# A change to a kernel

A Trainium2 kernel in Tile. Each change is traced through the code before it is run; then its result is given, and at the end why.

## The inputs

From the reference program:

~~~python
D_MODEL = 1024
BATCH = 1
SEQ = 1024
DEPTH = 1
ATTN_HEADS = 8
ATTN_KV_HEADS = 2
ATTN_HEAD_DIM = 64
ATTN_GROUP = ATTN_HEADS // ATTN_KV_HEADS
WINDOW = 128
ATTN_BLOCK = WINDOW
ATTN_Q_WIDTH = ATTN_HEADS * ATTN_HEAD_DIM
ATTN_KV_WIDTH = ATTN_KV_HEADS * ATTN_HEAD_DIM
MLSTM_HEADS = 4
MLSTM_QK_DIM = 64
MLSTM_V_DIM = 128
MLSTM_QK_WIDTH = MLSTM_HEADS * MLSTM_QK_DIM
MLSTM_V_WIDTH = MLSTM_HEADS * MLSTM_V_DIM
MLSTM_CHUNK = 128
CONV_WIDTH = 4
D_FF = -(-(8 * D_MODEL) // (3 * 256)) * 256
NORM_EPS = 1e-6
SPLIT_SIZES = (ATTN_Q_WIDTH, ATTN_KV_WIDTH, ATTN_KV_WIDTH,
               2 * MLSTM_QK_WIDTH, MLSTM_V_WIDTH,
               MLSTM_V_WIDTH, MLSTM_HEADS, MLSTM_HEADS,
               D_MODEL, D_MODEL)
IN_WIDTH = sum(SPLIT_SIZES)
kernel_name = "hybrid_swa_sink_alibi_mlstm_gated_swiglu"
_drawn_inputs = setup_inputs
def setup_inputs(seed: int = 0) -> dict:
    key = jax.random.key(seed)
    ks = jax.random.split(key, 20)
    f32 = jnp.float32
    def nrm(k, shape, scale):
        return jax.random.normal(k, shape, f32) * scale
    return {
        "x": nrm(ks[0], (BATCH, SEQ, D_MODEL), 1.0),
        "norm1_g": 1.0 + nrm(ks[1], (DEPTH, D_MODEL), 0.02),
        "w_in": nrm(ks[2], (DEPTH, D_MODEL, IN_WIDTH), D_MODEL ** -0.5),
        "conv_w": nrm(ks[3], (DEPTH, CONV_WIDTH, 2 * MLSTM_QK_WIDTH), CONV_WIDTH ** -0.5),
        "conv_b": nrm(ks[4], (DEPTH, 2 * MLSTM_QK_WIDTH), 0.01),
        "i_bias": nrm(ks[5], (DEPTH, MLSTM_HEADS), 0.1),
        "f_bias": jnp.linspace(3.0, 6.0, MLSTM_HEADS, dtype=f32)[None, :] + nrm(ks[6], (DEPTH, MLSTM_HEADS), 0.1),
        "mlstm_norm_g": 1.0 + nrm(ks[7], (DEPTH, MLSTM_V_WIDTH), 0.02),
        "attn_sinks": nrm(ks[8], (DEPTH, ATTN_HEADS), 0.5),
        "w_attn_branch": nrm(ks[9], (DEPTH, ATTN_Q_WIDTH, D_MODEL), ATTN_Q_WIDTH ** -0.5),
        "w_mlstm_branch": nrm(ks[10], (DEPTH, MLSTM_V_WIDTH, D_MODEL), MLSTM_V_WIDTH ** -0.5),
        "w_out": nrm(ks[11], (DEPTH, D_MODEL, D_MODEL), D_MODEL ** -0.5),
        "norm2_g": 1.0 + nrm(ks[12], (DEPTH, D_MODEL), 0.02),
        "w_ffn_gate": nrm(ks[13], (DEPTH, D_MODEL, D_FF), D_MODEL ** -0.5),
        "w_ffn_up": nrm(ks[14], (DEPTH, D_MODEL, D_FF), D_MODEL ** -0.5),
        "w_ffn_down": nrm(ks[15], (DEPTH, D_FF, D_MODEL), D_FF ** -0.5),
        "final_norm_g": 1.0 + nrm(ks[16], (D_MODEL,), 0.02),
    }
def setup_inputs(seed=0):
    import zlib
    import numpy as np
    out = dict(_drawn_inputs(seed))
    spreads = {}
    factors = {'norm1_g': 3.939,
     'conv_b': 30.729,
     'i_bias': 64.0,
     'mlstm_norm_g': 8.0,
     'attn_sinks': 32.361,
     'norm2_g': 4.062,
     'final_norm_g': 8.167}
    for name, (base, spread) in spreads.items():
        noise = np.random.default_rng([zlib.crc32(name.encode()), seed]).standard_normal(out[name].shape)
        drawn = base * np.exp(spread * noise) if base else spread * noise
        out[name] = __import__('jax').numpy.asarray(drawn.astype(out[name].dtype))
    for name, factor in factors.items():
        out[name] = (out[name] * factor).astype(out[name].dtype)
    return out
~~~

## The kernel

This version passes the check below. Parts that the changes do not touch are left out, as marked.

~~~python
from contextlib import ExitStack
import numpy as np
import concourse.bass as bass
import concourse.tile as tile
from concourse import mybir
from concourse._compat import with_exitstack
F32 = mybir.dt.float32
F32R = mybir.dt.float32r
AF = mybir.ActivationFunctionType
ALU = mybir.AluOpType
PSUM = bass.MemoryType.PSUM
P = 128
S = 1024
D = 1024
FF = 2816
KD = D // P
NF = FF // P
NT = S // P
HALF = 512
EPS = 1e-6
BIG = 3.0e38
# ... lines 22 to 31 stand in the diff
    wk = ctx.enter_context(tc.tile_pool(name="wk", bufs=3))
    sm = ctx.enter_context(tc.tile_pool(name="sm", bufs=2))
    dr = ctx.enter_context(tc.tile_pool(name="dr", bufs=1, space=bass.MemoryType.DRAM))
    pm = ctx.enter_context(tc.tile_pool(name="pm", bufs=3, space=PSUM))
    ph_a = ExitStack()
    pa = ph_a.enter_context(tc.tile_pool(name="pa", bufs=2, space=PSUM))
    ph_0 = ExitStack()
    p0 = ph_0.enter_context(tc.tile_pool(name="p0", bufs=6))
    def blk(name, dtype=F32, n=1024):
        return sb.tile([P, n], dtype, name=name, tag="blk", bufs=NB)
    def work(name, dtype=F32):
        return wk.tile([P, HALF], dtype, name=name, tag="wk", bufs=3)
    def mm_ps():
        return pm.tile([P, HALF], F32, name="mm", tag="mm", bufs=3)
    def sc_ps():
        return pa.tile([P, HALF], F32, name="sc", tag="sc", bufs=2)
    def tp_ps():
        return pa.tile([P, HALF], F32, name="tp", tag="tp", bufs=2)
    def po_ps():
        return pa.tile([P, HALF], F32, name="po", tag="po", bufs=1)
    lo_eng = [V]
    def split(hi, lo, src, eng=V):
        A.activation(hi, src, AF.Copy)
        eng.tensor_tensor(lo, src, hi.bitcast(F32), ALU.subtract)
    def weights(src, nk, w=P):
        return weights_split(weights_load(src, nk * w), nk, w)
    def weights_load(src, n):
        raw = wp.tile([P, n], F32, name="wraw", tag="wraw", bufs=2)
        nc.sync.dma_start(out=raw, in_=src)
        return raw
    def weights_split(raw, nk, w=P, parts_at=None):
# ... lines 63 to 65 left out
        def part(c):
            hi = wp.tile([P, per * w], F32R, name="whi", tag="whi", bufs=5)
            lo = wp.tile([P, per * w], F32R, name="wlo", tag="wlo", bufs=5)
            split(hi, lo, raw[:, c:c + per * w], lo_eng[0])
            parts.append((hi, lo))
        for c in range(0, n, per * w):
            part(c) if parts_at is None else parts_at.append(lambda c=c: part(c))
        def at(k):
            hi, lo = parts[k // per]
# ... lines 75 to 77 left out
    def product(ps, terms, between=None):
# ... lines 79 to 85 left out
    def hs(h):
        return slice(h * HALF, (h + 1) * HALF)
    def proj(wt, act, nk, h, ps=None, between=None):
        ps = mm_ps() if ps is None else ps
        product(ps, [wt(k) + act(k, h) for k in range(nk)], between)
        return ps
    def pv2(b):
        return b.rearrange("p (h t) -> p h t", h=2)
    prm = cp.tile([P, C_END], F32, name="prm")
# ... lines 95 to 99 left out
    idn = cp.tile([P, P], F32, name="idn")
# ... lines 101 to 103 left out
    Rt = cp.tile([P, S], F32, name="Rt")
    rstd1 = cp.tile([P, NT], F32, name="rstd1")
    def rstd_of(dst, ss, n, nt):
        V.tensor_scalar(dst[:, :nt], ss, 1.0 / n, EPS, ALU.mult, ALU.add)
        G.tensor_tensor(dst[:, :nt], dst[:, :nt], nhalf[:, :nt], ALU.pow)
    def rows_of(dst, rs, c0, ps):
        for t in range(4):
            T.matmul(ps[:, t * P:(t + 1) * P], rs[:, c0 + t:c0 + t + 1].to_broadcast([P, P]), idn, start=True, stop=True)
        A.activation(dst, ps, AF.Copy)
# ... lines 113 to 115 left out
    for _ in range(6):
        T.matmul(warm, ones_r, ones_r[:, 0:1].to_broadcast([P, HALF]), start=True, stop=True)
    u, wq = [], [None] * 4
    xrs = [p0.tile([P, S], F32, name="xr", tag="x", bufs=6) for k in range(4)]
    wr = [wp.tile([P, 1024], F32, name="wraw", tag="wraw", bufs=2) for i in range(2)]
# ... lines 121 to 133 left out
    todo = [[], []]
    for i in range(2):
        wq[i] = weights_split(wr[i], KD, parts_at=todo[i])
    for k in range(KD):
        xr = xrs[k]
        h_, l_ = blk("uh", F32R), blk("ul", F32R)
# ... lines 140 to 148 left out
        if k + 4 < KD:
            xr = p0.tile([P, S], F32, name="xr", tag="x", bufs=6)
# ... lines 151 to 157 left out
    for t in range(NT):
        x_ = p0.tile([P, S], F32, name="xt", tag="x", bufs=6)
# ... lines 160 to 171 left out
    for i in range(4):
        wt = wq[i] or weights(w_fm[i], KD)
# ... lines 174 to 186 left out
    wt = weights(w_fm[4], KD)
    khl = [[blk("kh", F32R), blk("kl", F32R)] for g in range(2)]
    for h in range(2):
        ps = proj(wt, u_, KD, h)
# ... lines 191 to 199 left out
    wt = weights(w_fm[5], KD)
# ... lines 201 to 203 left out
        ps = proj(wt, u_, KD, h)
        A.activation(vT[:, hs(h)], ps, AF.Copy)
    def v_tokens(h):
        pt = tp_ps()
# ... lines 208 to 224 left out
    pA = ph_a1.enter_context(tc.tile_pool(name="pA", bufs=2))
    o = [[None, None], [None, None]]
    st_a = {}
    def attn_a(n, g):
        half, pos = n // 4, (n % 4) * P
# ... lines 230 to 235 left out
        for p in range(2):
            src, d = pv2(qT[half][p])[rows, :, pos:pos + P], slice(2 * p, 2 * p + 2)
            A.activation(qs[rows, d], src, AF.Copy)
            G.tensor_tensor(qs[rest, d], src, qs[rows, d].bitcast(F32), ALU.subtract)
        for p in range(2):
# ... lines 241 to 246 left out
            for i in range(2):
                hh = 2 * p + i
# ... lines 249 to 251 left out
        nm = sm.tile([P, 4], F32, name="nm")
# ... lines 253 to 256 left out
        for hh in range(4):
            A.activation(sv[:, hh, c0:256], sv[:, hh, c0:256], AF.Exp, bias=nm[:, hh:hh + 1], scale=1.0,
                         accum_out=den[:, hh:hh + 1])
# ... lines 260 to 262 left out
        for hh in range(4):
            G.tensor_scalar(sv[:, hh, c0:256], sv[:, hh, c0:256], den[:, hh:hh + 1], 1.0, ALU.mult, ALU.mult)
        st_a[n, g] = sv
    def attn_b(n, g):
        half, pos = n // 4, (n % 4) * P
# ... lines 268 to 274 left out
        for kb in range(k0, 2):
# ... lines 276 to 278 left out
            hi = pA.tile([P, HALF], F32R, name="pth", bufs=3)
            lo = pA.tile([P, HALF], F32R, name="ptl", bufs=3)
# ... lines 281 to 283 left out
    def attn_c(n, g):
        half, pos = n // 4, (n % 4) * P
# ... lines 286 to 299 left out
    def conv_items():
        for i in range(4):
            wt = weights(w_fm[6 + i], KD)
            cr = blk("cr")
            for h in range(2):
# ... lines 305 to 312 left out
                for j in range(2, -1, -1):
                    lag = 3 - j
                    z0 = lag if h == 0 else 0
                    dst = acc if j else res
                    if j == 0 and z0:
                        V.tensor_copy(res[:, 0:z0], acc[:, 0:z0])
                    V.scalar_tensor_tensor(dst[:, z0:], cr[:, h * HALF + z0 - lag:(h + 1) * HALF - lag], cw(j),
                                           acc[:, z0:], ALU.mult, ALU.add)
                yield
    gt = cp.tile([P, 64], F32, name="gt")
    vbv = []
    def mv_items():
        for grp in range(2):
            lo_eng[0] = V if grp else G
            ws_ = [weights(w_mv[grp, i], 4, 260) for i in range(2)]
            lo_eng[0] = G
            for t in range(NT):
                if grp == 0 and t % 2 == 0:
                    vbv.append(blk("vb", F32, NX).rearrange("p (c h v) -> p c h v", c=2, h=4))
                ps = mm_ps()
                ts = slice(t * P, (t + 1) * P)
                for k in range(KD):
                    wh, wl = ws_[k // 4](k % 4)
                    T.matmul(ps[:, 0:260], u[k][0][:, ts], wh, start=(k == 0), stop=False)
                    T.matmul(ps[:, 0:260], u[k][0][:, ts], wl, start=False, stop=False)
                    T.matmul(ps[:, 0:260], u[k][1][:, ts], wh, start=False, stop=(k == KD - 1))
                vd = vbv[t // 2][:, t % 2, grp * 2:grp * 2 + 2]
                A.activation(vd[:, :, 0:128], pv2(ps[:, 0:256]), AF.Copy, scale=rstd1[:, t:t + 1])
                V.tensor_scalar(vd[:, :, 128], ps[:, 0:2], 1.0, 1.0, ALU.max, ALU.min)
                V.tensor_scalar(gt[:, grp * 32 + t * 4:grp * 32 + t * 4 + 4], ps[:, 256:260], rstd1[:, t:t + 1], None, ALU.mult)
                yield
    def silu_qk():
        for i in range(4):
            for h in range(2):
                r = pv2(qk[i // 2][h])[:, i % 2]
                A.activation(r, r, AF.Silu, bias=prm[:, C_CB + i:C_CB + i + 1])
    def run(it, n=1):
        for _ in range(n):
            next(it, None)
    def gate(dst, wt, h, sigmoid=True):
        ps = proj(wt, u_, KD, h)
# ... lines 354 to 366 stand in the diff
    lo_eng[0] = G
    attn_a(*units[0])
    run(conv)
    v_tokens(1)
    for i in range(16):
        if i + 1 < 16:
            attn_a(*units[i + 1])
        run(conv) if i < 7 else run(mvi, 2) if i < 15 else run(gai)
        attn_b(*units[i])
        if i > 0:
            attn_c(*units[i - 1])
        if i == 8:
            silu_qk()
    r32 = slice(0, 32)
    V.tensor_copy(selr, prm[0:64, C_SEL:C_SEL + 8])
    nmub = cp.tile([64, HALF], F32R, name="nmub")
    nmu = cp.tile([32, P], F32, name="nmu")
    gtok = cp.tile([P, 160], F32, name="gtok")
    def gates():
        gv = work("gv").rearrange("p (a t) -> p a t", a=4)
        pg = sc_ps()
        for a in range(2):
            T.transpose(pg[r32, a * P:(a + 1) * P], gt[:, a * 32:(a + 1) * 32], idn)
        ip, f_, na, lf = (gv[r32, a, :] for a in range(4))
        V.tensor_scalar(ip, pg[r32, 0:P], prm[r32, C_IB:C_IB + 1], None, ALU.add)
        V.tensor_scalar(f_, pg[r32, P:2 * P], prm[r32, C_FB:C_FB + 1], None, ALU.add)
        V.scalar_tensor_tensor(na, f_, -1.0, f_, ALU.mult, ALU.min)
        A.activation(na, na, AF.Exp)
        A.activation(na, na, AF.Ln, bias=1.0)
        V.scalar_tensor_tensor(lf, f_, 0.0, na, ALU.min, ALU.subtract)
        yield
        gw = pA.tile([P, NX], F32, name="gw", tag="Y", bufs=2)[:, 0:1024].rearrange("p (a t) -> p a t", a=8)
        z, wi, enm, wst, mu, b_, cz = (gw[r32, a, :] for a in range(7))
        V.tensor_tensor_scan(b_, ones[r32, :], lf, 0.0, ALU.mult, ALU.add)
        V.tensor_tensor(z, ip, b_, ALU.subtract)
# ... lines 402 to 421 left out
        A.activation(wi, mu, AF.Exp, bias=mp, scale=-1.0)
        V.tensor_tensor(na, b_, mu, ALU.add)
        A.activation(enm, na, AF.Exp, scale=-1.0)
        A.activation(wst, z, AF.Exp, bias=nmu[:, P - 1:P], scale=1.0)
# ... lines 426 to 435 left out
        pt = sc_ps()
# ... lines 437 to 442 left out
    hT = [None] * 4
# ... lines 444 to 451 left out
    def ml_a(c):
        pw = mm_ps()
        T.matmul(pw, selr[:, c:c + 1].to_broadcast([64, P]), nmub, start=True, stop=True)
        x_ = pA.tile([P, NX], F32, name="wsw", tag="X", bufs=2)
# ... lines 456 to 476 left out
    def ml_b(c):
# ... lines 478 to 491 left out
        if c < NT - 1:
            Cn = pA.tile([P, 2, 129], F32, name="C", bufs=2)
            for p in range(2):
# ... lines 495 to 498 left out
                for i in range(2):
                    r = slice(i * 64, i * 64 + 64)
                    if Cc is None:
                        V.tensor_copy(Cn[r, p], pcv[r, i])
                    else:
                        V.scalar_tensor_tensor(Cn[r, p], Cc[r, p], col(c, tdec, 2 * p + i)[r], pcv[r, i], ALU.mult, ALU.add)
            C[0] = Cn
        for p in range(2):
            pn = mm_ps() if p else tp_ps()
            pnv = pv2(pn[:, 0:258])
            for i in range(2):
                T.matmul(pnv[:, i], sw[:, slot(2 * p + i)], vc[:, 2 * p + i], start=True, stop=True)
            if c == 0:
                V.tensor_copy(num[:, 2 * p:2 * p + 2], pnv)
            else:
                V.tensor_tensor(num[:, 2 * p:2 * p + 2], pnv, num[:, 2 * p:2 * p + 2], ALU.add)
        den = sm.tile([P, 4], F32, name="mden")
        V.scalar_tensor_tensor(den, num[:, :, 128], -1.0, num[:, :, 128], ALU.mult, ALU.max)
# ... lines 517 to 519 left out
        for h in range(4):
            A.activation(hn[:, h * P:(h + 1) * P], num[:, h, 0:128], AF.Square, scale=den[:, h:h + 1],
                         accum_out=ssq[:, h:h + 1])
        rstd_of(ssq, ssq, 128, 4)
        V.tensor_tensor(den, den, ssq, ALU.mult)
        for h in range(4):
            V.tensor_scalar(hn[:, h * P:(h + 1) * P], num[:, h, 0:128], den[:, h:h + 1], None, ALU.mult)
        st_m[c, 1] = hn
    def ml_c(c):
        hn = st_m.pop((c, 1))
        if c % 2 == 0:
            hT[c // 2] = blk("hT")
        ph = po_ps()
        for h in range(4):
            T.transpose(ph[:, h * P:(h + 1) * P], hn[:, h * P:(h + 1) * P], idn)
        A.activation(hT[c // 2].rearrange("p (h t) -> p h t", h=4)[:, :, (c % 2) * P:(c % 2 + 1) * P],
                     ph.rearrange("p (h t) -> p h t", h=4), AF.Copy)
    gates_ = gates()
# ... lines 538 to 547 stand in the diff
        if c + 1 < NT:
            ml_a(c + 1)
        ml_b(c)
# ... lines 551 to 709 stand in the diff
        if i == 6:
            s_(6, sums[n, 5], x11)
        elif i == 7:
            s_(7, x11, x21)
        elif i == 3:
            s_(3, x12, sums[n, 6])
        src = {1: x11, 2: x12, 4: x22}
        hi = wp.tile([P, HALF], F32R, name="whi", tag="whi", bufs=5)
        lo = wp.tile([P, HALF], F32R, name="wlo", tag="wlo", bufs=5)
        split(hi, lo, src[i] if i in src else sums[n, i])
        hl[n, i] = (hi, lo)
    def three(ps, xh, xl, zh, zl, start, stop, more):
        T.matmul(ps, xh, zh, start=start, stop=False, skip_group_check=more)
        T.matmul(ps, xh, zl, start=False, stop=False, skip_group_check=more)
# ... lines 724 to 733 stand in the diff
    def h_sums(p, h):
        x11, x21, x12, x22 = (h[k] for k in range(4))
        def s_(i, a, b, op, eng):
            t = half("hs", "hs", 3)
            eng.tensor_tensor(t, a, b, op)
            h_store(p, i, t)
            return t
        s_(7, x11, x21, ALU.subtract, G)
# ... lines 742 to 820 stand in the diff
    draw, dop, sT, dtm = {}, {}, {}, {}
    def t_at(p):
        if (p // 2) not in sT:
            sT[p // 2] = blk("sT")
        return halves(sT[p // 2])[p % 2]
    def dload(c):
        i, p = DORD[c // NP2], c % NP2
        t = blk("ld")
        draw[c] = t
        nc.sync.dma_start(out=t[:, 0:HALF], in_=hd_[i - 1, p])
        def ld(k, j, dst=None):
            dst = half("lz", "ev", 6) if dst is None else dst
            nc.sync.dma_start(out=dst, in_=w_dn[2 * p + k, :, hs(j)])
            return dst
        z = t[:, HALF:1024]
        if i in (1, 2, 3):
            ld(*{1: (0, 0), 2: (1, 0), 3: (1, 1)}[i], z)
        elif i == 5:
            dtm[c] = ld(0, 0), ld(0, 1)
        elif i == 7:
            dtm[c] = ld(1, 1), ld(0, 1)
        elif i == 6:
            dtm[c] = (ld(1, 1),)
        else:
            dtm[c] = (ld(1, 0),)
    def dprep(c):
        i, p = DORD[c // NP2], c % NP2
        t = draw.pop(c)
        z, tm = t[:, HALF:1024], dtm.pop(c, None)
        if i == 5:
            G.tensor_tensor(t_at(p), *tm, ALU.add)
            A.activation(z, t_at(p), AF.Copy)
        elif i == 6:
            G.tensor_tensor(t_at(p), tm[0], t_at(p), ALU.add)
            A.activation(z, t_at(p), AF.Copy)
        elif i == 7:
            G.tensor_tensor(z, *tm, ALU.add)
        elif i == 4:
            G.tensor_tensor(z, tm[0], t_at(p), ALU.add)
# ... lines 860 to 875 stand in the diff
    e, xo, ss3 = {}, {}, {}
    def load_x2(t):
        xo[t] = blk("xo")
        nc.sync.dma_start(out=xo[t], in_=x2d[t])
    def add_r(t, d, src):
        V.scalar_tensor_tensor(xo[t][:, hs(d)], src, rstd2[:, t:t + 1], xo[t][:, hs(d)], ALU.mult, ALU.add)
    def square(t, d):
        if t not in ss3:
            ss3[t] = sm.tile([P, 4], F32, name="ss3", bufs=4)
        A.activation(work("junk"), xo[t][:, hs(d)], AF.Square, scale=D ** -0.5, accum_out=ss3[t][:, d:d + 1])
    def finish(t):
        ss = ss3[t]
        rs = ss[:, 3:4]
        V.tensor_scalar(rs, ss[:, 0:1], ss[:, 1:2], EPS, ALU.add, ALU.add)
        G.tensor_tensor(rs, rs, nhalf[:, 0:1], ALU.pow)
        for d in range(2):
            x_ = xo[t][:, hs(d)]
            V.scalar_tensor_tensor(x_, x_, rs, g3[:, hs(d)], ALU.mult, ALU.mult)
            nc.sync.dma_start(out=out[0, t * P:(t + 1) * P, hs(d)], in_=x_)
    def evacuated(i, t, ps):
        if t == 0 and i in (1, 5, 3):
            e[i] = quarters("e")
        if i in (1, 5, 3):
            A.activation(e[i][t], ps, AF.Copy)
        elif i == 2:
            add_r(t, 0, ps)
            square(t, 0)
        elif i == 6:
            v, c12 = e[1][t], e[3][t]
            V.tensor_tensor(v, ps, v, ALU.add)
            V.tensor_tensor(c12, c12, v, ALU.subtract)
# ... lines 907 to 910 left out
        elif i == 7:
            w, c22 = e[1][t], e[5][t]
            V.tensor_tensor(w, ps, w, ALU.add)
# ... lines 914 to 921 left out
    for q, i in enumerate(DORD):
        more = i in (2, 3)
        if i in (1, 6, 4):
            b1 = [bank(0, t) for t in range(4)]
        elif i in (5, 7):
# ... lines 927 to 934 left out
        for p in range(NP2):
            c = q * NP2 + p
            if c + LD < NC_:
                dload(c + LD)
            if c + LP < NC_:
                dprep(c + LP)
            if p < NP2 - tail:
                for t in range(4):
                    dmm(bs[t], c, t, p == 0 and not more, p == NP2 - 1, more)
        for t in range(4):
            for p in range(NP2 - tail, NP2):
                dmm(bs[t], q * NP2 + p, t, False, p == NP2 - 1, more)
            evacuated(i, t, bs[t])
def _layout(i):
    f = np.float32
    a = {k: np.asarray(v) for k, v in i.items()}
    x = a["x"][0]
    xT = np.ascontiguousarray(x.T).reshape(KD, P, S)
    par = np.zeros((P, C_END), f)
    par[:, C_G1:C_G1 + 8] = a["norm1_g"][0].reshape(8, P).T
    par[:, C_G2:C_G2 + 8] = a["norm2_g"][0].reshape(8, P).T
    par[:, C_G3:C_G3 + 8] = a["final_norm_g"].reshape(8, P).T
    par[:, C_GM:C_GM + 4] = a["mlstm_norm_g"][0].reshape(4, P).T
    par[:, C_CW:C_CW + 16] = a["conv_w"][0].reshape(4, 4, P).transpose(2, 1, 0).reshape(P, 16)
    par[:, C_CB:C_CB + 4] = a["conv_b"][0].reshape(4, P).T
    par[:, C_SINK:C_SINK + 8] = a["attn_sinks"][0][None, :]
    par[0:32, C_IB] = np.tile(a["i_bias"][0], 8)
    par[0:32, C_FB] = np.tile(a["f_bias"][0], 8)
    r = np.arange(64) % 32
    par[0:64, C_SEL:C_SEL + 8] = r[:, None] // 4 == np.arange(8)[None, :]
    par[0:64, C_HM:C_HM + 4] = r[:, None] % 4 == np.array([0, 2, 1, 3])[None, :]
    causal = np.arange(P)[:, None] <= np.arange(P)[None, :]
    cst = np.concatenate([np.eye(P, dtype=f), np.where(causal, 0.0, -1.0e30).astype(f)], axis=1)
    dist = (np.arange(P)[:, None] - np.arange(2 * P)[None, :] + P)
    valid = (dist >= 0) & (dist < P)
    slopes = np.exp2(-8.0 * np.arange(1, 9, dtype=f) / 8).astype(f)
    ab = np.stack([np.where(valid, -(sl * dist.astype(f)), -BIG).astype(f) for sl in slopes])
    import ml_dtypes
    abias = np.ascontiguousarray(ab.transpose(1, 0, 2)).reshape(P, 2048).astype(ml_dtypes.bfloat16)
    def cols(w):
        K, N = w.shape
# ... lines 976 to 994 stand in the diff
    nc = _bacc.Bacc("TRN2", target_bir_lowering=False, num_devices=1, dynamic_dma_scratch_size=1024)
    arrays, args = {}, []
    for name, arr in zip(_NAMES, _layout(inputs)):
        arr = np.ascontiguousarray(arr)
        arrays[f"in_{name}_dram"] = arr
        args.append(nc.dram_tensor(f"in_{name}_dram", arr.shape, mybir.dt.from_np(arr.dtype), kind="ExternalInput").ap())
    args.append(nc.dram_tensor("out_0_dram", (1, S, D), F32, kind="ExternalOutput").ap())
    with tile.TileContext(nc) as tc:
        hybrid_block(tc, *args)
    r = _run(nc, [arrays], core_ids=[0])
    return r.results[0]["out_0_dram"]
~~~

## The check

Each version is built for the chip and then run in the instruction-level simulator with its race detector on. The run must end, and the outputs must be finite and agree with the reference within bounds. A version can fail by a data race, a semaphore race, a deadlock, NaN or inf, wrong values, a read of memory that it has not written, or a refusal by the build. The simulator fills memory that was never written with NaN and refuses most reads of bytes that still belong to an earlier tile. Tile gives a tile its slot at its first write; tiles of one tag take their slots in the order in which the code first writes them, while other ready work may be reordered; a deadlock over slots is found when the kernel is built.

## Change 1, to the kernel above

~~~diff
--- before.py
+++ after.py
@@ -22,10 +22,10 @@
 BF16 = mybir.dt.bfloat16
 C_G1, C_G2, C_G3, C_GM, C_CW, C_CB, C_SINK, C_IB, C_FB, C_SEL, C_HM, C_END = 0, 8, 16, 24, 28, 44, 48, 56, 57, 58, 66, 70
 @with_exitstack
-def hybrid_block(ctx, tc, xT, xt, par, g3row, cst, abias, w_fm, w_mv, w_br, w_o, w_gu, w_dn, out):
+def hybrid_block(ctx, tc, xT, xt, par, g3row, cst, abias, w_fm, w_mv, w_br, w_pr, w_dn, out):
     nc = tc.nc
     V, A, G, T = nc.vector, nc.scalar, nc.gpsimd, nc.tensor
-    NB, NB2, NX = 37, 5, 1032
+    NB, NX = 37, 1032
     cp = ctx.enter_context(tc.tile_pool(name="cp", bufs=1))
     sb = ctx.enter_context(tc.tile_pool(name="sb", bufs=1))
     wp = ctx.enter_context(tc.tile_pool(name="wp", bufs=1))
@@ -354,13 +354,17 @@
         V.tensor_tensor(dst, ps, Rt[:, hs(h)], ALU.mult)
         if sigmoid:
             A.activation(dst, dst, AF.Sigmoid)
-    mg = []
+    gad = dr.tile([KD, P, S], F32, name="gad")
+    gmd = dr.tile([KD, P, S], F32, name="gmd")
+    od = dr.tile([2, 2, P, S], F32, name="od")
     def ga_items():
         for j in range(KD):
             wt = weights(w_fm[10 + j], KD)
-            mg.append(blk("mg"))
+            ga = blk("ga")
             for h in range(2):
-                gate(mg[j][:, hs(h)], wt, h, False)
+                gate(ga[:, hs(h)], wt, h, False)
+                if h:
+                    nc.sync.dma_start(out=gad[j], in_=ga)
                 yield
     conv, mvi, gai = conv_items(), mv_items(), ga_items()
     units = [(n, g) for n in range(NT) for g in range(2)]
@@ -538,10 +542,48 @@
     run(gates_)
     run(gai)
     attn_c(*units[15])
+    for h in range(2):
+        for p in range(2):
+            nc.sync.dma_start(out=od[h, p], in_=o[h][p])
     ph_a1.close()
     pA = ph_a.enter_context(tc.tile_pool(name="pA2", bufs=2))
     for _ in gates_:
         run(gai)
+    NP2 = NF // 2
+    PG, PO, PF, PN = 0, 6, 10, 10 + 2 * NP2
+    ORDER = (1, 6, 5, 7, 2, 3, 4)
+    LA = 4
+    def halves(t):
+        return t[:, 0:HALF], t[:, HALF:1024]
+    def first_two(n0, *steps):
+        return [(n, i) for i2 in steps for n in (n0, n0 + 1) for i in i2]
+    SEQ = first_two(PG, (1,), (2,), (5,), (6, 7), (3, 4)) + [(n, i) for n in range(PG + 2, PO) for i in ORDER]
+    NSG = len(SEQ)
+    for a, b in ((PO, PF), (PF, PN)):
+        SEQ += first_two(a, (1, 5), (6, 7), (2, 3, 4)) + [(n, i) for n in range(a + 2, b) for i in ORDER]
+    fz = {}
+    def z_of(n):
+        return fz["u" if n < PO else "m" if n < PF else "f"]
+    def operand(w, i, kt, R, k=1.0):
+        (z11, z12), (z21, z22) = halves(R[2 * kt]), halves(R[2 * kt + 1])
+        if i > 3:
+            dst, a, b, op = {5: (z11, z11, z12, ALU.subtract), 6: (z11, z22, z11, ALU.add),
+                             7: (z12, z12, z22, ALU.subtract), 4: (z21, z21, z11, ALU.subtract)}[i]
+            (V if kt % 2 else G).tensor_tensor(dst, a, b, op)
+        else:
+            dst = {1: z11, 2: z21, 3: z22}[i]
+        z = blk("z" + w, F32R)
+        split(z[:, 0:HALF], z[:, HALF:1024], dst)
+        fz[w][i, kt] = halves(z)
+    fz["u"] = {(i, kt): tuple(b[:, hs(h)] for b in u[2 * kt + o_])
+               for i, o_, h in ((1, 0, 0), (2, 1, 0), (3, 1, 1)) for kt in range(4)}
+    fz["m"], fz["f"] = {}, {}
+    U_ = {}
+    def u_load(kt):
+        for k in (2 * kt, 2 * kt + 1):
+            U_[k] = blk("xz")
+            nc.sync.dma_start(out=U_[k], in_=xT[k])
+            A.activation(U_[k], U_[k], AF.Copy, scale=prm[:, C_G1 + k:C_G1 + k + 1])
     ml_a(0)
     run(gai)
     for c in range(NT):
@@ -551,159 +593,48 @@
         run(gai)
         if c > 0:
             ml_c(c - 1)
+        if c in (2, 5):
+            u_load(c // 3)
+        if c in (3, 6):
+            for i in (5, 6, 7, 4):
+                operand("u", i, c // 3 - 1, U_)
     ml_c(NT - 1)
     run(gai, 16)
     ph_a.close()
     lo_eng[0] = V
-    ph_b = ExitStack()
-    pB = ph_b.enter_context(tc.tile_pool(name="pB", bufs=1))
     pb = ctx.enter_context(tc.tile_pool(name="pb", bufs=1, space=PSUM))
-    def blk2(name, dtype=F32):
-        return pB.tile([P, NX], dtype, name=name, tag="blk2", bufs=NB2)[:, 0:1024]
+    pC = ctx.enter_context(tc.tile_pool(name="pC", bufs=1))
+    def half(name, tag, bufs):
+        return pC.tile([P, HALF], F32, name=name, tag=tag, bufs=bufs)
+    def ev_(name):
+        return half(name, "ev", 7)
     n_mm = [0]
     def mm_ps():
         n_mm[0] += 1
-        if n_mm[0] % 2:
-            return pm.tile([P, HALF], F32, name="mm", tag="mm", bufs=3)
-        return pb.tile([P, HALF], F32, name="mb", tag="mb", bufs=3)
+        return bank(n_mm[0] % 2, 0)
     def st_ps():
         return pb.tile([P, HALF], F32, name="st", tag="st", bufs=2)
-    os_ = [[None, None], [None, None]]
-    for h in range(2):
-        for p in range(2):
-            hi, lo = blk("oh", F32R), blk2("ol", F32R)
-            split(hi, lo, o[h][p])
-            os_[h][p] = (pv2(hi), pv2(lo))
-    o_ = lambda k, h: tuple(b[:, k % 2] for b in os_[h][k // 2])
-    for j in range(KD):
-        wt = weights(w_br[j], 4)
-        A.activation(mg[j], mg[j], AF.Sigmoid)
-        for h in range(2):
-            ps = proj(wt, o_, 4, h)
-            V.tensor_tensor(mg[j][:, hs(h)], ps, mg[j][:, hs(h)], ALU.mult)
-    hs_ = [[None, None], [None, None]]
-    for i in range(4):
-        wt = weights(w_fm[18 + i], KD)
-        for h in range(2):
-            if i % 2 == 0:
-                hs_[h][i // 2] = (pv2(blk2("hh", F32R)), pv2(blk("hl", F32R)))
-            sg = work("sg")
-            gate(sg, wt, h)
-            for q in range(2):
-                V.scalar_tensor_tensor(sg[:, q * 256:(q + 1) * 256],
-                                       hT[h * 2 + q][:, i * 256:(i + 1) * 256], prm[:, C_GM + i:C_GM + i + 1],
-                                       sg[:, q * 256:(q + 1) * 256], ALU.mult, ALU.mult)
-            hi, lo = (b[:, i % 2] for b in hs_[h][i // 2])
-            split(hi, lo, sg)
-    h_ = lambda k, h: tuple(b[:, k % 2] for b in hs_[h][k // 2])
-    m = []
-    for j in range(KD):
-        wt = weights(w_fm[22 + j], KD)
-        wy = weights(w_br[8 + j], 4)
-        sgs = []
-        for h in range(2):
-            sg = work("sg")
-            gate(sg, wt, h)
-            sgs.append(sg)
-        for h in range(2):
-            sg = sgs[h]
-            ps = proj(wy, h_, 4, h)
-            V.tensor_tensor(sg, ps, sg, ALU.mult)
-            V.tensor_tensor(mg[j][:, hs(h)], sg, mg[j][:, hs(h)], ALU.add)
-        hi, lo = blk("mh", F32R), blk("ml", F32R)
-        split(hi, lo, mg[j])
-        m.append((hi, lo))
-    m_ = lambda k, h: (m[k][0][:, hs(h)], m[k][1][:, hs(h)])
-    x2d = dr.tile([NT, P, D], F32, name="x2d")
-    hd_ = dr.tile([7, NF // 2, P, HALF], F32, name="hd_")
-    ss2 = cp.tile([P, 2, 8], F32, name="ss2")
-    x2t = {}
-    def to_tokens(xc, j, h):
-        pt = st_ps()
-        for t in range(4):
-            T.transpose(pt[:, t * P:(t + 1) * P], xc[:, h * HALF + t * P:h * HALF + (t + 1) * P], idn)
-        d = j // 4
-        for q in range(2):
-            tp = h * 2 + q
-            if j % 4 == 0:
-                x2t[tp] = pv2(blk("x2"))
-            dst = x2t[tp][:, :, (j % 4) * P:(j % 4 + 1) * P]
-            src = pv2(pt[:, q * 256:(q + 1) * 256])
-            if q == 0:
-                A.activation(dst, src, AF.Copy)
-            else:
-                V.tensor_copy(dst, src)
-        if j % 4 == 3:
-            for t in range(h * 4, h * 4 + 4):
-                x_, junk = x2t[t // 2][:, t % 2], work("junk")
-                if j == 3 or t % 2 == 0:
-                    A.activation(junk, x_, AF.Square, accum_out=ss2[:, d, t:t + 1])
-                else:
-                    V.tensor_tensor_reduce(junk, x_, x_, 1.0, 0.0, ALU.mult, ALU.add, ss2[:, d, t:t + 1])
-                nc.sync.dma_start(out=x2d[t, :, hs(d)], in_=x_)
-    fz = {i: [None] * 4 for i in range(1, 8)}
-    F_ = []
-    def halves(t):
-        return t[:, 0:HALF], t[:, HALF:1024]
-    def f_split(i, kt, src):
-        z = blk("z", F32R)
-        split(z[:, 0:HALF], z[:, HALF:1024], src)
-        fz[i][kt] = z
-    def f_even(kt):
-        z11, z12 = halves(F_[2 * kt])
-        f_split(1, kt, z11)
-        f_t(5, kt, z11, z11, z12, ALU.subtract)
-    def f_t(i, kt, dst, a, b, op):
-        (V if kt % 2 else G).tensor_tensor(dst, a, b, op)
-        f_split(i, kt, dst)
-    def half(name, tag, bufs):
-        return pC.tile([P, HALF], F32, name=name, tag=tag, bufs=bufs)
-    ph_b.close()
-    pC = ctx.enter_context(tc.tile_pool(name="pC", bufs=1))
-    later = []
-    for j in range(KD):
-        wt = weights(w_o[j], KD)
-        xr = wp.tile([P, 1024], F32, name="xr2", tag="wraw", bufs=2)
-        nc.sync.dma_start(out=xr, in_=xT[j])
-        xc = blk("xc")
-        f = blk("f")
-        F_.append(f)
-        g = prm[:, C_G2 + j:C_G2 + j + 1]
-        for h in range(2):
-            ps = proj(wt, m_, KD, h)
-            V.tensor_tensor(xc[:, hs(h)], ps, xr[:, hs(h)], ALU.add)
-            A.activation(f[:, hs(h)], xc[:, hs(h)], AF.Copy, scale=g)
-            later.append((xc, j, h))
-            if len(later) > 1:
-                to_tokens(*later.pop(0))
-        if j % 2 == 1 and j < 6:
-            f_even(j // 2)
-        elif j == 6:
-            f_split(1, 3, F_[6][:, 0:HALF])
-    rstd2 = cp.tile([P, 8], F32, name="rstd2")
     def bank(s, i):
         if i == 3:
             return st_ps()
         if s == 0:
             return pm.tile([P, HALF], F32, name="mm", tag="mm", bufs=3)
         return pb.tile([P, HALF], F32, name="mb", tag="mb", bufs=3)
-    ORDER = (1, 6, 5, 7, 2, 3, 4)
-    NP2 = NF // 2
-    SEQ = [(n, i) for i2 in ((1, 5), (6, 7), (2, 3, 4)) for n in range(2) for i in i2]
-    SEQ += [(n, i) for n in range(2, 2 * NP2) for i in ORDER]
-    LA = 4
     raws, hl, sums = {}, {}, {}
     def load_pair(n):
-        raws[n] = [wp.tile([P, 1024], F32, name="wraw", tag="wraw", bufs=2), blk("wr2")]
+        if n in raws or n >= PN:
+            return
+        r = [wp.tile([P, 1024], F32, name="wraw", tag="wraw", bufs=2), blk("wr2")]
         for i in range(2):
-            nc.sync.dma_start(out=raws[n][i], in_=w_gu[n, i])
+            nc.sync.dma_start(out=r[i], in_=w_pr[n, i])
+        raws[n] = [x for t in r for x in halves(t)]
     def prep(g):
         n, i = SEQ[g]
-        if n and i == 6 and n + 1 < 2 * NP2:
+        if i == 6 and n + 1 not in (PG + 1, PO, PO + 1, PF, PF + 1):
             load_pair(n + 1)
-        (x11, x12), (x21, x22) = halves(raws[n][0]), halves(raws[n][1])
+        x11, x12, x21, x22 = raws[n]
         def s_(k, a, b):
-            sums[n, k] = half("s_", "ws", 5)
+            sums[n, k] = half("s_", "ws", 4)
             G.tensor_tensor(sums[n, k], a, b, ALU.add)
         if i in (5, 6) and (n, 5) not in sums:
             s_(5, x21, x22)
@@ -724,10 +655,155 @@
         T.matmul(ps, xl, zh, start=False, stop=stop, skip_group_check=more)
     def seven(ps, n, i, more=False):
         hi, lo = hl.pop((n, i))
+        z = z_of(n)
         for kt in range(4):
             c = slice(kt * P, (kt + 1) * P)
-            zh, zl = halves(fz[i][kt])
+            zh, zl = z[i, kt]
             three(ps, hi[:, c], lo[:, c], zh, zl, kt == 0 and not more, kt == 3, more)
+    bks, evs = {}, {}
+    def product7(n, i, dst, out):
+        s = n % 2
+        b, e = bks.setdefault(n, {}), evs.setdefault(n, {})
+        k = {1: 0, 2: 0, 6: 1, 7: 2, 4: 2, 5: 3, 3: 3}[i]
+        more = i in (2, 3, 4)
+        if not more:
+            b[k] = bank(s, k)
+        seven(b[k], n, i, more)
+        if i == 1:
+            e["v"] = ev_("v")
+            A.activation(e["v"], b[0], AF.Copy)
+        elif i == 6:
+            V.tensor_tensor(e["v"], b[1], e["v"], ALU.subtract)
+        elif i == 5:
+            e["d5"] = ev_("d5")
+            A.activation(e["d5"], b[3], AF.Copy)
+        elif i == 7:
+            e["w"] = ev_("w")
+            V.tensor_tensor(e["w"], b[2], e["v"], ALU.add)
+            G.tensor_tensor(e["w"], e["w"], e["d5"], ALU.subtract)
+            out(n, 3, e["w"])
+        elif i == 2:
+            out(n, 0, b[0])
+        else:
+            ij = 1 if i == 3 else 2
+            c = dst(n, ij)
+            V.tensor_tensor(c, b[k], e["v"], ALU.subtract if i == 3 else ALU.add)
+            out(n, ij, c)
+    def out_gate(n, ij, c):
+        j, h = 2 * n + ij // 2, ij % 2
+        dst = c if ij else ev_("c")
+        (V if ij in (0, 1) else G).tensor_tensor(dst, c, Rt[:, hs(h)], ALU.mult)
+        A.activation(dst, dst, AF.Sigmoid)
+        if j >= 4:
+            nc.sync.dma_start(out=gmd[j - 4, :, hs(h)], in_=dst)
+            return
+        for q in range(2):
+            t = hT[h * 2 + q][:, j * 256:(j + 1) * 256]
+            V.scalar_tensor_tensor(t, t, prm[:, C_GM + j:C_GM + j + 1], dst[:, q * 256:(q + 1) * 256], ALU.mult, ALU.mult)
+    load_pair(PG)
+    load_pair(PG + 1)
+    u_load(2)
+    for g in range(LA):
+        prep(g)
+    todo_u = [lambda i=i, kt=kt: operand("u", i, kt, U_) for i in (5, 6, 7, 4) for kt in (2, 3)]
+    todo_u[0]()
+    u_load(3)
+    os_, hs_, mg, gmv, wt_y = {}, {}, {}, {}, {}
+    def load_o(h, p):
+        os_[h, p] = blk("o")
+        nc.sync.dma_start(out=os_[h, p], in_=od[h, p])
+    def split_o(h, p):
+        hi, lo = blk("oh", F32R), blk("ol", F32R)
+        split(hi, lo, os_[h, p])
+        os_[h, p] = (pv2(hi), pv2(lo))
+    def load_g(j):
+        for d, src, nm in ((mg, gad, "mg"), (gmv, gmd, "gv")):
+            d[j] = blk(nm)
+            nc.sync.dma_start(out=d[j], in_=src[j])
+    for g in range(NSG):
+        n, i = SEQ[g]
+        if g + LA < NSG:
+            prep(g + LA)
+        if g > 0 and todo_u[g:g + 1]:
+            todo_u[g]()
+        product7(n, i, lambda n, ij: ev_("c"), out_gate)
+        if n == PO - 1:
+            if i == 7:
+                for h in range(2):
+                    for p in range(2):
+                        load_o(h, p)
+                load_g(0)
+            elif i in (2, 3):
+                split_o(i - 2, 0)
+                split_o(i - 2, 1)
+                if i == 2:
+                    wt_y[0] = weights(w_br[0], 4)
+    for h in range(2):
+        for p in range(2):
+            hi, lo = (pv2(blk("hh", F32R)), pv2(blk("hl", F32R)))
+            hs_[h, p] = hi, lo
+            for q in range(2):
+                c = slice(q * 256, (q + 1) * 256)
+                split(hi[:, :, c], lo[:, :, c], pv2(hT[h * 2 + q][:, p * HALF:(p + 1) * HALF]))
+    o_ = lambda k, h: tuple(b[:, k % 2] for b in os_[h, k // 2])
+    h_ = lambda k, h: tuple(b[:, k % 2] for b in hs_[h, k // 2])
+    for j in range(KD):
+        if j + 1 < KD:
+            load_g(j + 1)
+        wt = wt_y.get(j) or weights(w_br[j], 4)
+        wy = weights(w_br[8 + j], 4)
+        if j == KD - 1:
+            load_pair(PO)
+            load_pair(PO + 1)
+            prep(NSG)
+            prep(NSG + 1)
+        A.activation(mg[j], mg[j], AF.Sigmoid)
+        for h in range(2):
+            ps = proj(wt, o_, 4, h)
+            V.tensor_tensor(mg[j][:, hs(h)], ps, mg[j][:, hs(h)], ALU.mult)
+        for h in range(2):
+            ps = proj(wy, h_, 4, h)
+            V.tensor_tensor(gmv[j][:, hs(h)], ps, gmv[j][:, hs(h)], ALU.mult)
+            G.tensor_tensor(mg[j][:, hs(h)], gmv[j][:, hs(h)], mg[j][:, hs(h)], ALU.add)
+        if j % 2:
+            for i in (1, 5):
+                operand("m", i, j // 2, mg)
+    x2d = dr.tile([NT, P, D], F32, name="x2d")
+    hd_ = dr.tile([7, NP2, P, HALF], F32, name="hd_")
+    ss2 = cp.tile([P, NT, KD], F32, name="ss2")
+    rstd2 = cp.tile([P, 8], F32, name="rstd2")
+    F_, xres, later = {}, {}, []
+    def to_tokens(xc, j, h):
+        pt = st_ps()
+        for t in range(4):
+            T.transpose(pt[:, t * P:(t + 1) * P], xc[:, t * P:(t + 1) * P], idn)
+        x_, junk = work("x2"), work("junk")
+        for q in range(2):
+            c = slice(q * 256, (q + 1) * 256)
+            if q == 0:
+                A.activation(x_[:, c], pt[:, c], AF.Copy)
+            else:
+                V.tensor_copy(x_[:, c], pt[:, c])
+        for t in range(4):
+            c = slice(t * P, (t + 1) * P)
+            A.activation(junk[:, c], x_[:, c], AF.Square, accum_out=ss2[:, h * 4 + t, j:j + 1])
+        nc.sync.dma_start(out=x2d[h * 4:(h + 1) * 4, :, j * P:(j + 1) * P].rearrange("t p c -> p t c"),
+                          in_=x_.rearrange("p (t c) -> p t c", t=4))
+    def load_res(n, ij):
+        j, h = 2 * (n - PO) + ij // 2, ij % 2
+        xres[n, ij] = half("xr", "hs", 3)
+        nc.sync.dma_start(out=xres[n, ij], in_=xT[j, :, hs(h)])
+    def out_x(n, ij, c):
+        j, h = 2 * (n - PO) + ij // 2, ij % 2
+        xc = c if ij else ev_("xc")
+        (V if ij == 0 else G).tensor_tensor(xc, c, xres.pop((n, ij)), ALU.add)
+        if j not in F_:
+            F_[j] = blk("f")
+        A.activation(F_[j][:, hs(h)], xc, AF.Copy, scale=prm[:, C_G2 + j:C_G2 + j + 1])
+        later.append((xc, j, h))
+        if len(later) > 1:
+            to_tokens(*later.pop(0))
+    sgs = {}
     def h_store(p, i, src):
         if i:
             nc.sync.dma_start(out=hd_[i - 1, p], in_=src)
@@ -742,79 +818,18 @@
         s1 = s_(5, x21, x22, ALU.subtract, G)
         s2 = s_(6, s1, x11, ALU.subtract, G)
         s_(3, x12, s2, ALU.add, V)
-    def done(n, ij, sg, c):
-        dst = sg[ij]
+    def dst_h(n, ij):
+        return sgs[n][ij] if n % 2 == 0 else ev_("c")
+    def out_h(n, ij, c):
+        dst = sgs[n][ij]
         if n % 2 == 0:
             (G if ij == 3 else V).tensor_tensor(dst, c, Rt[:, hs(ij % 2)], ALU.mult)
             A.activation(dst, dst, AF.Silu)
         else:
             (V if ij in (0, 2) else G).tensor_tensor(dst, c, dst, ALU.mult)
-            h_store(n // 2, {0: 1, 1: None, 2: 2, 3: 4}[ij], dst)
-    sgs, bks, evs = {}, {}, {}
-    def product7(n, i):
-        s = n % 2
-        b, e = bks.setdefault(n, {}), evs.setdefault(n, {})
-        if i == 1 and s == 0:
-            sg = [x for _ in range(2) for x in halves(blk("sg"))]
-            sgs[n] = sgs[n + 1] = sg
-        sg = sgs[n]
-        k = {1: 0, 2: 0, 6: 1, 7: 2, 4: 2, 5: 3, 3: 3}[i]
-        more = i in (2, 3, 4)
-        if not more:
-            b[k] = bank(s, k)
-        seven(b[k], n, i, more)
-        def ev(name):
-            e[name] = half(name, "ev", 6)
-            return e[name]
-        if i == 1:
-            A.activation(ev("v"), b[0], AF.Copy)
-        elif i == 6:
-            V.tensor_tensor(e["v"], b[1], e["v"], ALU.subtract)
-        elif i == 5:
-            A.activation(ev("d5"), b[3], AF.Copy)
-        elif i == 7:
-            V.tensor_tensor(ev("w"), b[2], e["v"], ALU.add)
-            G.tensor_tensor(e["w"], e["w"], e["d5"], ALU.subtract)
-            if n == 0:
-                for h in range(2):
-                    rows_of(Rt[:, hs(h)], rstd2, h * 4, pm.tile([P, HALF], F32, name="mm", tag="mm", bufs=3))
-            done(n, 3, sg, e["w"])
-        elif i == 2:
-            done(n, 0, sg, b[0])
-        else:
-            ij = 1 if i == 3 else 2
-            c = sg[ij] if s == 0 else ev("c")
-            V.tensor_tensor(c, b[k], e["v"], ALU.subtract if i == 3 else ALU.add)
-            done(n, ij, sg, c)
-            if i == 4 and s == 1:
-                h_sums(n // 2, sg)
-    load_pair(0)
-    load_pair(1)
-    for g in range(LA):
-        prep(g)
-    def f_rest(kts):
-        for kt in kts:
-            z11, z12 = halves(F_[2 * kt])
-            z21, z22 = halves(F_[2 * kt + 1])
-            if kt == 3:
-                f_t(5, kt, z11, z11, z12, ALU.subtract)
-            f_t(6, kt, z11, z22, z11, ALU.add)
-        for kt in kts:
-            z12, z22 = F_[2 * kt][:, HALF:1024], F_[2 * kt + 1][:, HALF:1024]
-            f_t(7, kt, z12, z12, z22, ALU.subtract)
-    f_rest(range(4))
-    to_tokens(*later.pop(0))
-    for kt in range(4):
-        z21, z22 = halves(F_[2 * kt + 1])
-        f_split(2, kt, z21)
-        f_split(3, kt, z22)
-        f_t(4, kt, z21, z21, F_[2 * kt][:, 0:HALF], ALU.subtract)
-    V.tensor_tensor(rstd2, ss2[:, 0], ss2[:, 1], ALU.add)
-    rstd_of(rstd2, rstd2, D, NT)
-    for g, (n, i) in enumerate(SEQ):
-        if g + LA < len(SEQ):
-            prep(g + LA)
-        product7(n, i)
+            h_store((n - PF) // 2, {0: 1, 1: None, 2: 2, 3: 4}[ij], dst)
+            if ij == 2:
+                h_sums((n - PF) // 2, sgs[n])
     DORD = (1, 5, 2, 3, 6, 7, 4)
     NC_ = 7 * NP2
     LD, LP = 6, 4
@@ -860,16 +875,54 @@
         hi, lo = blk("xzh", F32R), blk("xzl", F32R)
         split(hi, lo, t)
         dop[c] = hi, lo
+    todo = [("m", i, kt, mg) for i in (6, 7, 2, 3, 4) for kt in range(4)]
+    last_x = {1: [(1, 0), (1, 1)], 6: [(1, 2), (5, 0)], 5: [(5, 1), (5, 2)], 7: [(6, 0), (6, 1)],
+              2: [(1, 3), (6, 2), (7, 0)], 3: [(5, 3), (6, 3)], 4: [(7, 1), (7, 2), (7, 3)]}
+    res_at = {1: 3, 6: 0, 5: 1, 7: 2}
+    prep(NSG + 2)
+    prep(NSG + 3)
+    for g in range(NSG, len(SEQ)):
+        n, i = SEQ[g]
+        if g + LA < len(SEQ):
+            prep(g + LA)
+        if n < PF:
+            if i in res_at:
+                load_res(n, res_at[i])
+            if n == PF - 1 and i == 6:
+                load_pair(PF)
+            if n == PF - 1 and i == 2:
+                load_pair(PF + 1)
+            product7(n, i, lambda n, ij: ev_("c"), out_x)
+            if n == PF - 1:
+                for i_, kt in last_x[i]:
+                    operand("f", i_, kt, F_)
+                if i == 4:
+                    todo = [("f", i_, kt, F_) for i_ in (2, 3, 4) for kt in range(4)]
+        else:
+            if i == 1 and n % 2 == 0:
+                sgs[n] = sgs[n + 1] = [x for _ in range(2) for x in halves(blk("sg"))]
+            if (n, i) == (PF, 7):
+                for h in range(2):
+                    rows_of(Rt[:, hs(h)], rstd2, h * 4, pm.tile([P, HALF], F32, name="mm", tag="mm", bufs=3))
+            product7(n, i, dst_h, out_h)
+            if later:
+                to_tokens(*later.pop(0))
+                V.tensor_reduce(rstd2, ss2, mybir.AxisListType.X, ALU.add)
+                rstd_of(rstd2, rstd2, D, NT)
+        if n == PN - 1 and i in (7, 2, 3):
+            for c in {7: range(LP), 2: range(2), 3: range(2, LP)}[i]:
+                (dload if i == 7 else dprep)(c)
+        for _ in range(2):
+            if todo:
+                operand(*todo.pop(0))
     def dmm(ps, c, t, start, stop, more):
         (xh, zh), (xl, zl) = (halves(x) for x in dop[c])
         ts = slice(t * P, (t + 1) * P)
         three(ps, xh[:, ts], xl[:, ts], zh, zl, start, stop, more)
     def quarters(name):
         return [x for _ in range(2) for x in halves(blk(name))]
-    for c in range(LD):
+    for c in range(LP, LD):
         dload(c)
-    for c in range(LP):
-        dprep(c)
     g3 = blk("g3")
     nc.sync.dma_start(out=g3, in_=g3row)
     b1, b2 = None, None
@@ -976,19 +1029,19 @@
         return np.ascontiguousarray(w.reshape(K // P, P, N // P, P).transpose(2, 1, 0, 3)).reshape(N // P, P, K)
     w = a["w_in"][0]
     aq = w[:, 0:512].reshape(D, 2, 4, 64).transpose(0, 2, 1, 3).reshape(D, 512)
-    w_fm = cols(np.concatenate([aq, w[:, 512:1280], w[:, 2312:3336], w[:, 1792:2304], w[:, 3336:4360]], axis=1))
+    w_fm = cols(np.concatenate([aq, w[:, 512:1280], w[:, 2312:3336]], axis=1))
     mv = w[:, 1280:1792]
     g0 = np.concatenate([mv[:, 0:256], w[:, 2304:2308]], axis=1)
     g1 = np.concatenate([mv[:, 256:512], w[:, 2308:2312]], axis=1)
     w_mv = np.stack([g.reshape(2, 4, P, 260).transpose(0, 2, 1, 3).reshape(2, P, 1040) for g in (g0, g1)])
     wa = a["w_attn_branch"][0].reshape(2, 4, 64, D).transpose(1, 0, 2, 3).reshape(512, D)
     w_br = np.concatenate([cols(wa), cols(a["w_mlstm_branch"][0])], axis=0)
-    w_o = cols(a["w_out"][0])
-    w_gu = np.stack([cols(a[k][0]).reshape(NF // 2, 2, P, 4, 2, P).transpose(0, 1, 2, 4, 3, 5).reshape(NF // 2, 2, P, D)
-                     for k in ("w_ffn_gate", "w_ffn_up")], axis=1).reshape(NF, 2, P, D)
+    pairs = lambda t: cols(t).reshape(t.shape[1] // 256, 2, P, 4, 2, P).transpose(0, 1, 2, 4, 3, 5).reshape(-1, 2, P, D)
+    gu = np.stack([pairs(a[k][0]) for k in ("w_ffn_gate", "w_ffn_up")], axis=1).reshape(-1, 2, P, D)
+    w_pr = np.concatenate([pairs(np.concatenate([w[:, 1792:2304], w[:, 3336:4360]], axis=1)), pairs(a["w_out"][0]), gu])
     w_dn = a["w_ffn_down"][0].reshape(NF, P, D)
-    return [xT, x.reshape(NT, P, D), par, np.tile(a["final_norm_g"][None, :], (P, 1)), cst, abias, w_fm, w_mv, w_br, w_o, w_gu, w_dn]
-_NAMES = ["xT", "xt", "par", "g3row", "cst", "abias", "w_fm", "w_mv", "w_br", "w_o", "w_gu", "w_dn"]
+    return [xT, x.reshape(NT, P, D), par, np.tile(a["final_norm_g"][None, :], (P, 1)), cst, abias, w_fm, w_mv, w_br, w_pr, w_dn]
+_NAMES = ["xT", "xt", "par", "g3row", "cst", "abias", "w_fm", "w_mv", "w_br", "w_pr", "w_dn"]
 def kernel(**inputs):
     import concourse.bacc as _bacc
     from concourse.bass_utils import run_bass_kernel_spmd as _run
~~~

### Trace

1. The diff, in order.
   - Signature: `w_o` and `w_gu` become `w_pr`. `NB2` goes and `NB` stays 37.
   - `mg` in SBUF becomes the DRAM tile `gad`; `gmd` and `od` are new DRAM tiles beside it. `ga` is a passing `blk`.
   - After attention, `o` is stored to `od`. `SEQ`, `operand`, `fz` and `u_load` are defined.
   - In the mLSTM loop, `u_load` runs at c = 2, 5 and `operand` at c = 3, 6.
   - The `pB` pool goes. `pC` opens with tags `ev` (7), `ws` (4), `hs` (3); PSUM tags are `mm` 3, `mb` 3, `st` 2.
   - The gates of `out_gate`, the out-projection and the FFN's gate/up products all use `product7`, each with its own output function.
   - `to_tokens` works per half, and `ss2` grows to [P, 8, 8].
   - The last hunks change the loop from `NSG`, the down-projection start and the host layout.

2. Layout. `pairs` gives 512/256 = 2 plus 1024/256 = 4 gate pairs, 4 for `w_out`, and 22 for gate/up interleaved. PO = 6, PF = 10 and PN = 32 match. `w_fm` keeps 4 + 6 + 8 = 18 tiles, and the last read is `w_fm[10 + 7]`. Indices agree.

3. Arithmetic of `operand`. Order 5, 6, 7, 4 forms z11−z12, then z22 plus that, then z12−z22, then z21 minus the sum, as the removed `f_t` calls did. For "u", operands 1, 2, 3 are slices of `u[2*kt]` (first half) and `u[2*kt+1]` (both halves), matching z11, z21, z22. For "f", `last_x` takes (1,3) at i = 2, just after ij = 0 writes `F_[6]` half 0. (5,3) at i = 3 follows ij = 1, and (7,3) comes at i = 4. No operand is read before its writer.

4. Engines. Does GpSimd receive PSUM? The Trainium skill says it cannot touch it. `out(n, 0, b[0])` goes to V in `out_gate` (`ij in (0, 1)`), in `out_x` (`ij == 0`) and in `out_h`. The other ij pass SBUF tiles. Closed.

5. `st` banks: at (7,7) `to_tokens` asks for a third `st` while `b[3]` of pairs 6 and 7 hold both. The products (6,2) and (6,3) do not need it and may be scheduled first. `V.tensor_tensor(c, b[k], e["v"], ...)` at i = 3 then frees one. Its `ev` demand there is v6, v7, w6, w7, xc, c = 6 of 7. A stall, not a cycle.

6. `dload` still says `half("lz", "ev", 6)` while `ev_` says 7. Whether the pool accepts unequal counts under one tag is builder behaviour that nothing printed settles, so nothing is rested on it.

7. Tag `blk`, 37 slots, in the mLSTM loop. The 16 `uh`/`ul` tiles stay live, because `fz["u"]` refers to every `u[k]`. At c = 6 there are also hT 3, `xz` 2, `zu` 8, and about 4 of `qk` and `vb`: near 33. As the chunks end, `qk` and `vb` release. `U_[0..3]` release after their four operands.

8. `blk` at the start of the gates. Live: u 16, hT 4 (read until the `hs_` splits after the loop), `zu` for kt 0 and 1 = 4 × 2 = 8. Sum 28. First writes then follow in code order:
   - `load_pair(PG)`, `load_pair(PG + 1)`: two `wr2`, 30.
   - `u_load(2)`: `U_[4]`, `U_[5]`, 32.
   - `todo_u[0]` = (5,2): one `zu`, 33.
   - `u_load(3)`: `U_[6]`, `U_[7]`, 35.
   - g = 1, (5,3): 36. g = 2, (6,2): 37.
   - g = 3, (6,3): the 38th tile.

9. Can something release in time? Candidates:
   - The u tiles are read by (n,1), (n,2), (n,3) for every n up to 5, so none goes before the last gate pair.
   - The old `zu` tiles are read by all six n as well.
   - `U_[4]` and `U_[5]` are read by (4,2), which is `todo_u[6]`.
   - `wr2` of pair 0 is freed by the split for (0,4), index 11 of `SEQ`. With `whi` at 5 slots, that split needs seven of the indices 0 to 10 released. Indices 0 to 5 run without z6. Index 6, (0,6), needs the missing z(6,3).
   - In code order this is already a cycle.

10. Step 9 must allow for reordering. Index 10 is (0,3); it needs `u` slices and its split but not z6, so its matmuls could run ahead of (0,6). That frees a `whi`, lets (0,4) split, and returns one `wr2`. So z(6,3) might get a slot, and the 38th tile alone does not prove the hang.

11. Carry on with that most generous schedule. The next `blk` first write is `load_pair(2)`'s `wr2` (in `prep` of (1,6) at g = 4, ahead of `todo_u[4]`). (0,6) and (1,6) can run, indices 12 and 13 are prepared, pair 1's `wr2` returns and the new one takes its place. Live: u 16, hT 4, old `zu` 8, `U_[4..7]` 4, new `zu` 4, `wr2` 1 = 37. Next comes z(7,2), the 38th. The `wr2` of pair 2 frees only at (2,4), index 20. Indices 7 and 9, (0,7) and (1,7), hold `whi` until z7 exists. Products 4 of pairs 0 and 1 need z4, whose kt 2 and 3 come later still.

12. A bound free of order. The first release among `U_[4..7]` needs seven new `zu`: (5,2), (5,3), (6,2), (6,3), (7,2), (7,3), (4,2). With all `wr2` ignored: 16 + 4 + 8 + 4 + 7 = 39 against 37. hT cannot release early, since its readers write `hh`/`hl`, which come later in the same tag's order. The u and old `zu` tiles wait on pair 5, which needs every `zu`. No schedule fits.

13. Remaining places. In the branch loop `blk` peaks near 36 (`oh`/`ol` 8, `hh`/`hl` 8, mg 8, z 8, and a few), within 37. `todo` for "m" supplies 6 and 7 by the end of trip 3, before (6,6) on trip 4, and z4 by trip 9, before (6,4) on trip 10. `load_pair(PF)` at (9,6) precedes `prep` of (10,1) at (9,7). These close.

14. Weighing. The `blk` shortage in the first gate pairs is certain on every schedule: the write of a `zu` tile waits for a slot whose holders wait for that tile. It should be found as a slot deadlock when the kernel is built. The unequal `ev` count is only a possible earlier refusal. The forecast is a deadlock.

Verdict before the run: it deadlocks (chance of passing: 6 in 100).

### Result

The version was refused by the build.

~~~text
AssertionError: In a pool, same tags must have the same bufs, align_bytes and offset, but bufs 6 != 7 or align_bytes 32 != 32 or offset None != None for ev
  line 991, in hybrid_block: dload(c + LD)
  line 854, in dload: dtm[c] = ld(0, 0), ld(0, 1)
  line 847, in ld: dst = half("lz", "ev", 6) if dst is None else dst
  line 608, in half: return pC.tile([P, HALF], F32, name=name, tag=tag, bufs=bufs)
~~~

## Trying a fix

Step 6 found the refused tag: `ev_` makes `ev` with 7, `ld` asks for 6. Mend `ld`. Step 12's 39 against 37 `blk` slots would show next: operand 5 moves into unused second halves of `u[2*kt]`, and `todo_u` finishes `kt` 2 first.

~~~diff
--- before.py
+++ after.py
@@ -573,7 +573,10 @@
         else:
             dst = {1: z11, 2: z21, 3: z22}[i]
-        z = blk("z" + w, F32R)
-        split(z[:, 0:HALF], z[:, HALF:1024], dst)
-        fz[w][i, kt] = halves(z)
+        if w == "u" and i == 5 and kt > 1:
+            z = tuple(b[:, hs(1)] for b in u[2 * kt])
+        else:
+            z = halves(blk("z" + w, F32R))
+        split(z[0], z[1], dst)
+        fz[w][i, kt] = z
     fz["u"] = {(i, kt): tuple(b[:, hs(h)] for b in u[2 * kt + o_])
                for i, o_, h in ((1, 0, 0), (2, 1, 0), (3, 1, 1)) for kt in range(4)}
@@ -601,4 +604,9 @@
     ml_c(NT - 1)
     run(gai, 16)
+    for kt in range(2):
+        z = tuple(b[:, hs(1)] for b in u[2 * kt])
+        for dst, src in zip(z, fz["u"][5, kt]):
+            V.tensor_copy(dst, src.bitcast(F32))
+        fz["u"][5, kt] = z
     ph_a.close()
     lo_eng[0] = V
@@ -706,5 +714,5 @@
     for g in range(LA):
         prep(g)
-    todo_u = [lambda i=i, kt=kt: operand("u", i, kt, U_) for i in (5, 6, 7, 4) for kt in (2, 3)]
+    todo_u = [lambda i=i, kt=kt: operand("u", i, kt, U_) for kt in (2, 3) for i in (5, 6, 7, 4)]
     todo_u[0]()
     u_load(3)
@@ -845,5 +853,5 @@
         nc.sync.dma_start(out=t[:, 0:HALF], in_=hd_[i - 1, p])
         def ld(k, j, dst=None):
-            dst = half("lz", "ev", 6) if dst is None else dst
+            dst = half("lz", "ev", 7) if dst is None else dst
             nc.sync.dma_start(out=dst, in_=w_dn[2 * p + k, :, hs(j)])
             return dst
~~~

The `ev` counts agree. At the gates `blk` holds 16 + 4 + 6 = 26; two `wr2` and four `U_` make 32, three `zu` 35; two `U_` leave, then one `wr2` and three `zu` reach 37. Each operand is still made before its product, and the second halves are overwritten only after the last `gai` read. The risks are the tight `blk` count in the out-projection, the SBUF total and faults not yet reached. Chance of passing: 66 in 100.

The patched version passed the check.

The run confirms that the patched version builds and agrees with the reference in the simulator; it was not run on a chip. The patch cures the `ev` fault. It adds four `V.tensor_copy` calls and makes `kt` 3's operands 5, 6 and 7 later in `todo_u`; operand 4 keeps its place. No run tested the `blk` edits alone. "Step 12's 39 against 37" is too high: the first release needs five new `zu`, which makes 37. Step 11's 38 still stands.

## Why change 1 failed

Tiles of one tag share `bufs` slots, so every `tile()` call with that tag in a pool has to declare one count. The message states this rule. Before the change `product7` and `ld` both said 6, and that agreement protected the line. The first `dload` calls have `i` = 1 and pass `z` in, so the odd count is met only at a chunk with `i` = 5.

On a chip. The build refuses this version, so no program exists and nothing reaches a chip.

The trace in hindsight. Step 6 met the fault and set it aside: "Whether the pool accepts unequal counts under one tag is builder behaviour that nothing printed settles". The tag check sits in the `tile()` call that traces the body, while scheduling is done on leaving the TileContext. So the refusal comes before any slot deadlock, and step 14 ranked the two in the wrong order.

The result does not refute the `blk` shortage of steps 8 to 12: the build stopped first, and no run had the `ev` edit alone. Step 12's bound is too high, though. `U_[4]` is last read by the split of (7,2) and by the `tensor_tensor` of (4,2), which runs before that call's `blk`, so its release needs five new `zu`, not seven. With all `wr2` ignored that is 16 + 4 + 8 + 4 + 5 = 37, which fits.

The shortage rests on step 11. The `wr2` of pair 2 is first written before z(7,2) and cannot be freed before it, which makes 38 against 37, so a second fault is likely.

The patched version does not have it. Operand 5 takes no `blk` slot of its own at the gates, and `U_[4]` and `U_[5]` are released before the last three `zu` are written. With three `wr2` live the peak is 16 + 4 + 6 + 3 + 2 + 6 = 37.

To carry over. When a change alters the `bufs` of a tag in a pool, find every `tile()` call with that tag, untouched helpers included, and compare the counts; the message asks the same of `align_bytes` and `offset`. This check speaks while the body is traced, before Tile schedules slots, so it ranks ahead of a slot deadlock.
